# A change to a kernel

A Trainium2 kernel in Tile for eight cores. Each change is traced through the code before it is run; then its result is given, and at the end why.

## The inputs

From the reference program:

~~~python
D_MODEL = 2048
BATCH = 1
SEQ = 128
DEPTH = 2
DEC_BATCH = 1
DEC_SEQ = 128
PAST_LEN = 128
GRID_W = 64
A_WIDTH = 1024
A_HEADS = 8
A_DK = A_WIDTH // A_HEADS
A_DV = A_WIDTH // A_HEADS
B_WIDTH = 1024
B_GROUPS = 4
B_CHUNK = 128
C_GROUPS = 4
SCAN_CHUNK = 64
D_FF = 5632
CONV_W = 3
N_HGRN_LAYERS = (DEPTH + 1) // 2
IN_WIDTH_0 = 5 * A_WIDTH + 2 * B_WIDTH
IN_SPLITS = (A_WIDTH, 2 * A_WIDTH, 3 * A_WIDTH, 4 * A_WIDTH, 5 * A_WIDTH, 5 * A_WIDTH + B_WIDTH)
EPS = 1e-6
kernel_name = 'hybrid_hgrn2_gmlp_fnet_convffn_diffusion_step'
_first_inputs = setup_float32
_narrow_inputs = setup_float32
~~~

The reference program's inputs, by name, type and shape, before any split over the cores:

~~~text
x_prompt: bfloat16 [1, 128, 2048]
x_sample: bfloat16 [1, 128, 2048]
state_l0_hgrn: bfloat16 [1, 2, 8, 128, 128]
c: bfloat16 [1, 2048]
c_ctx: bfloat16 [2048]
mod_w_0: bfloat16 [2048, 12288]
mod_b_0: bfloat16 [12288]
norm1_0: bfloat16 [2048]
w_in_0: bfloat16 [2048, 7168]
hgrn_lb: bfloat16 [2, 2, 1024]
hgrn_gnorm_0: bfloat16 [128]
gmlp_vnorm_0: bfloat16 [1024]
gmlp_ws_0: bfloat16 [4, 128, 128]
gmlp_bs_0: bfloat16 [4, 128]
w_out_0: bfloat16 [2048, 2048]
norm2_0: bfloat16 [2048]
ffn_up_0: bfloat16 [2048, 11264]
ffn_conv_w_0: bfloat16 [3, 11264]
ffn_conv_b_0: bfloat16 [11264]
ffn_down_0: bfloat16 [5632, 2048]
mod_w_1: bfloat16 [2048, 12288]
mod_b_1: bfloat16 [12288]
norm1_1: bfloat16 [2048]
w_out_1: bfloat16 [2048, 2048]
norm2_1: bfloat16 [2048]
ffn_up_1: bfloat16 [2048, 11264]
ffn_conv_w_1: bfloat16 [3, 11264]
ffn_conv_b_1: bfloat16 [11264]
ffn_down_1: bfloat16 [5632, 2048]
final_norm: bfloat16 [2048]
~~~

## The kernel

This version passes the check below. Parts that the changes do not touch are left out, as marked.

~~~python
import numpy as np
import ml_dtypes
from concourse import mybir
import concourse.bass as bass
BF = mybir.dt.bfloat16
F = mybir.dt.float32
U16 = mybir.dt.uint16
AF = mybir.ActivationFunctionType
ALU = mybir.AluOpType
EPS = 1e-6
GROUPS = [list(range(8))]
def input_shard_spec():
    every = ("core_a", "core_b", "hbm")
    return {"w_in_0": (None, every), "x_prompt": (None, None, every), "x_sample": (None, None, every)}
def _tables():
    f = np.arange(512, dtype=np.float64)
    ang = 2 * np.pi * np.outer(f, f) / 512.0
    cc, ss = np.cos(ang) / 16.0, np.sin(ang) / 16.0
    dd = np.stack([np.concatenate([cc[:, h * 256:(h + 1) * 256], ss[:, h * 256:(h + 1) * 256]], axis=1) for h in range(2)])
    n = np.arange(128, dtype=np.float64)
    an = 2 * np.pi * np.outer(n, n) / 128.0
    sq = np.concatenate([np.cos(an) / 16.0, -np.sin(an) / 16.0], axis=1)
# ... lines 23 to 29 left out
    b = ml_dtypes.bfloat16
    return dd.astype(b), np.concatenate([sq, np.eye(128), mf, mb], axis=1).astype(b), pm
def kernel(tc, ins, outs):
    nc = tc.nc
# ... lines 34 to 41 left out
    NG = 4
    from contextlib import ExitStack
    with ExitStack() as st:
# ... lines 45 to 54 left out
        def throttle(ins, n):
            hist.append((ins, n))
            room, j = 1200000, len(hist) - 1
            while j >= 0 and room >= hist[j][1]:
                room -= hist[j][1]
                j -= 1
            if j >= 0:
                tc.add_manual_dep(ins.ins, hist[j][0].ins.name, mybir.DependencyInfo(mybir.DependencyClass.Sync, mybir.DependencyReason.DATA), reason="dma depth")
        def wtile(side=False):
            if side:
                return wp2[0].tile([128, 4096], BF, name="v", tag="v")
            return wp.tile([128, 4096], BF, name="w", tag="w")
        def psA():
            return pa.tile([128, 512], F, name="acc", tag="acc")
        def psS():
            return pb.tile([128, 512], F, name="sm", tag="sm")
        def psT():
            return pb.tile([128, 1024], BF, name="smt", tag="sm")
        def bc_mid(ap, n):
            return ap.unsqueeze(1).to_broadcast([ap.shape[0], n, ap.shape[1]])
        ones = cp.tile([128, 1], BF, name="ones")
        v.memset(ones[:], 1.0)
        onesb = cp.tile([128, 128], BF, name="onesb")
        v.memset(onesb[:], 1.0)
        onesf = cp.tile([128, 128], F, name="onesf")
        v.memset(onesf[:], 1.0)
        mhalf = cp.tile([128, 1], F, name="mhalf")
        v.memset(mhalf[:], -0.5)
        identf = cp.tile([128, 128], F, name="identf")
        rst = cp.tile([128, 4, 33], F, name="rst")
        v.memset(rst[:], 0.0)
        v.memset(rst[:, :, 0:1], 1.0)
        fx = [ka.tile([128, 2, 4, 33], F, name=f"fx{t}") for t in range(2)]
        for t in range(2):
            v.memset(fx[t][:, 0, :, 32:33], 0.0)
            v.memset(fx[t][:, 1, :, 0:1], 0.0)
        rowsE = cp.tile([128, 128], BF, name="rowsE")
        rowsA = cp.tile([128, 128], BF, name="rowsA")
        rowsB = cp.tile([128, 128], BF, name="rowsB")
        g.memset(rowsE[:], 0.0)
        g.memset(rowsA[:], 0.0)
        g.memset(rowsB[:], 0.0)
        sct = [cp.tile([128, 2, 64], BF, name=f"sct{t}") for t in range(2)]
        vz = [cp.tile([128, 2, 128], BF, name=f"vz{t}") for t in range(2)]
        msg = [ka.tile([128, 8, 128], BF, name=f"msg{t}") for t in range(2)]
        for t in range(2):
            g.memset(msg[t][:], 0.0)
            g.memset(sct[t][:], 0.0)
            g.memset(vz[t][:], 0.0)
        wd5 = cp.tile([128, 2048], BF, name="wd5")
        g.memset(wd5[64:128, :], 0.0)
        act_ = [cp.tile([128, 6, 128], BF, name=f"act{t}") for t in range(2)]
        for t in range(2):
            g.memset(act_[t][64:128, 5, :], 0.0)
        small = []
        def load(out, in_):
            throttle(sp.dma_start(out=out, in_=in_), 2 * int(np.prod(out.shape)))
            if small:
                o, i = small.pop(0)
                sp.dma_start(out=o, in_=i)
        win = ins["w_in_0"]
        win0 = wtile()[:].rearrange("p (k c) -> p k c", c=256)
        win0s = win[:, 0:256].rearrange("(k p) c -> p k c", p=128)
        craw = cp.tile([128, 2, 16], BF, name="craw")
        sp.dma_start(out=craw[:, 0, :], in_=ins["c_ctx"][:].rearrange("(p k) -> p k", k=16))
        sp.dma_start(out=craw[:, 1, :], in_=ins["c"][0, :].rearrange("(p k) -> p k", k=16))
        xin = [ins["x_prompt"][0], ins["x_sample"][0]]
        xo = [cp.tile([128, 256], BF, name=f"xo{t}") for t in range(2)]
        for t in range(2):
            sp.dma_start(out=xo[t][:], in_=xin[t][:, :])
        load(win0[:, 0:4, :], win0s[:, 0:4, :])
        pid = sp.partition_id()
        consts = cp.tile([128, 512], BF, name="consts")
        sp.dma_start(out=consts[:], in_=const_d[:, :])
        v.tensor_copy(identf[:], consts[:, 256:384])
        seqC, seqS = consts[:, 0:128], consts[:, 128:256]
        ident = consts[:, 256:384]
        modw = [ins["mod_w_0"], ins["mod_w_1"]]
        def load_mod(l, j, side=False):
            w = wtile(side)
            wv = w[:].rearrange("p (k c) -> p k c", c=256)
            src = modw[l][:, bass.ds(pid * 256 + j * 2048, 256)].rearrange("(p k) c -> p k c", k=16)
            for h in range(NG):
                n = 16 // NG
                load(wv[:, n * h:n * h + n, :], src[:, n * h:n * h + n, :])
            return wv
        wm_sc = load_mod(0, 1)
        sp.dma_start(out=rowsE[0:12, :], in_=ins["mod_b_0"][:].rearrange("(j c) -> j c", j=6)[:, bass.ds(pid * 256, 256)].rearrange("j (a c) -> j a c", a=2))
        sp.dma_start(out=rowsE[12:14, :], in_=ins["norm1_0"][bass.ds(pid * 256, 256)].rearrange("(a c) -> a c", a=2))
        wm_sh = load_mod(0, 0)
        def row(tile, r0, src, n):
            small.append((tile[r0:r0 + n, :], src))
        row(rowsA, 34, ins["hgrn_lb"][:, :, bass.ds(pid * 128, 128)], 4)
        row(rowsA, 38, ins["hgrn_gnorm_0"][:].unsqueeze(0), 1)
        row(rowsA, 39, ins["gmlp_vnorm_0"][bass.ds(pid * 128, 128)].unsqueeze(0), 1)
        wsr = cp.tile([128, 128], BF, name="wsr")
        small.append((wsr[:], ins["gmlp_ws_0"][bass.ds(pid // 2, 1), :, :].rearrange("a p q -> (a p) q")))
        bsB = cp.tile([128, 128], BF, name="bsB")
        small.append((bsB[:], ins["gmlp_bs_0"][bass.ds(pid // 2, 1), :].to_broadcast([128, 128])))
        pm = cp.tile([128, 8], F, name="pm")
        small.append((pm[:], pm_d[bass.ds(pid, 1), :].to_broadcast([128, 8])))
        st0 = cp.tile([128, 2, 128], BF, name="st0")
        small.append((st0[:], ins["state_l0_hgrn"][0, :, bass.ds(pid, 1), :, :].rearrange("d a k v -> k (d a) v")))
        for i, nm in enumerate(["norm2_0", "norm1_1", "norm2_1", "final_norm"]):
            row(rowsA, 26 + 2 * i, ins[nm][bass.ds(pid * 256, 256)].rearrange("(a c) -> a c", a=2), 2)
        row(rowsA, 12, ins["mod_b_1"][:].rearrange("(j c) -> j c", j=6)[:, bass.ds(pid * 256, 256)].rearrange("j (a c) -> j a c", a=2), 12)
        for l in range(2):
            cw, cb = ins[f"ffn_conv_w_{l}"], ins[f"ffn_conv_b_{l}"]
            b0 = 44 * l
            for h in range(2):
                o = 5632 * h
                row(rowsB, b0 + 15 * h, cw[:, bass.ds(pid * 704 + o, 640)].rearrange("t (i c) -> t i c", c=128), 15)
# ... lines 167 to 169 left out
        vdst = [k1.tile([128, 8, 1], F, name=f"vdst{t}") for t in range(2)]
        adst = [[k1.tile([128, 2080], BF, name=f"adst{t}{i}") for i in range(3)] for t in range(2)]
        stdst = k1.tile([128, 8, 256], BF, name="stdst")
        allo = [stdst[:]] + [x[:] for x in vdst + adst[0] + adst[1]]
        cc = st.enter_context(tc.collective(replica_groups=GROUPS, shared_outs=allo, sems=29))
        semi = [0]
        def slots(tile, n):
            return tile[:, 0:8 * n].rearrange("p (r f) -> p r f", f=n)
        def bcast(dst, src, repeat=None, rearrange=None):
            sem = cc.sems[semi[0]]
            semi[0] += 1
            inc = cc.remote_dma_broadcast_einops(dst, src, remote_sem=sem, repeat=repeat, rearrange=rearrange)
            cc.wait_inc(sem, inc, acquire=[dst])
        def rsqrt(out, in_, scale):
            v.tensor_scalar(out, in_, scale, EPS, op0=ALU.mult, op1=ALU.add)
            g.tensor_tensor(out, out, mhalf[:], op=ALU.pow)
        sc = cp.tile([128, 2, 16], BF, name="sc")
        s.activation(sc[:], craw[:], AF.Silu)
        def columns(rt, nm):
            p = psT()
            pe.transpose(p[:, 0:128], rt[:], ident)
            c = cp.tile([128, 128], F, name=nm)
            v.tensor_copy(c[:], p[:, 0:128])
            return c
        colE = columns(rowsE, "colE")
        modv = [cp.tile([128, 12, 2], F, name=f"modv{l}") for l in range(2)]
        svec = [[cp.tile([128, 2, 2], F, name=f"svec{l}{i}") for i in range(2)] for l in range(2)]
        pay = [[[cp.tile([128, 260], BF, name=f"pay{t}{l}{i}") for i in range(2)] for l in range(2)] for t in range(2)]
        def mod_mm(l, j, wv):
            p = psS()
            for ct in range(2):
                for k in range(16):
                    pe.matmul(p[:, 2 * ct:2 * ct + 2], wv[:, k, ct * 128:(ct + 1) * 128], sc[:, :, k], start=k == 0, stop=k == 15)
            mb = colE[:, 2 * j:2 * j + 2] if l == 0 else colA[:, 12 + 2 * j:14 + 2 * j]
            mv = modv[l][:, 2 * j:2 * j + 2, :]
            v.tensor_tensor(mv, p[:, 0:4].rearrange("p (a b) -> p a b", b=2), mb.unsqueeze(2).to_broadcast([128, 2, 2]), op=ALU.add)
            if j in (1, 4):
                i = j // 4
                nw = colE[:, 12:14] if l + i == 0 else colA[:, 24 + 4 * l + 2 * i:26 + 4 * l + 2 * i]
                v.scalar_tensor_tensor(svec[l][i][:], mv, 1.0, nw.unsqueeze(2).to_broadcast([128, 2, 2]), op0=ALU.add, op1=ALU.mult)
            if j in (0, 3):
                for t in range(2):
                    v.tensor_copy(pay[t][l][j // 3][:, 0:258].rearrange("p (a b) -> p a b", b=129)[:, :, 128], mv[:, :, t])
        mod_mm(0, 1, wm_sc)
        mod_mm(0, 0, wm_sh)
        def residual(l, j, t, p, x, xn=None, cts=(0, 1)):
            if xn is None:
                xn = kr.tile([128, 2, 128], F, name="xr", tag=f"xr{t}", bufs=2)
            for ct in cts:
                v.scalar_tensor_tensor(xn[:, ct, :], p[:, ct * 128:(ct + 1) * 128], modv[l][:, 2 * j + ct, t:t + 1], x[:, ct, :], op0=ALU.mult, op1=ALU.add)
            return xn
        def squares(x, sqx=None, cts=(0, 1)):
            if sqx is None:
                sqx = kr.tile([128, 2, 128], BF, name="sqx", tag="sqx", bufs=3)
            s.activation(sqx[:, cts[0]:cts[-1] + 1, :], x[:, cts[0]:cts[-1] + 1, :], AF.Square)
            return sqx
        def send_ss(sqx, out):
            pss = psS()
            for ct in range(2):
                pe.matmul(pss[:, 0:1], sqx[:, ct, :], ones[:], start=ct == 0, stop=ct == 1)
            v.tensor_copy(out[:, 0:1], pss[:, 0:1])
            v.tensor_tensor(out[:, 1:2], pss[:, 0:1], out[:, 0:1], op=ALU.subtract)
        def payload(l, i, t, x, sqx=None, cts=(0, 1)):
            pl = pay[t][l][i]
            sqx = squares(x, sqx, cts)
            for ct in cts:
                v.tensor_scalar(pl[:, ct * 129:ct * 129 + 128], x[:, ct, :], svec[l][i][:, ct, t:t + 1], None, op0=ALU.mult)
            return sqx
        def send(l, i, t, sqx, dst):
            pl = pay[t][l][i]
            send_ss(sqx, pl[:, 258:260])
            bcast(slots(dst, 260), pl[:], repeat="R p f -> S p R f")
        def row_scale(dst, n):
            rq = kr.tile([128, 1], F, name="rq", tag="rq")
            v.reduce_sum(rq[:], slots(dst, n)[:, :, n - 2:n], axis=mybir.AxisListType.XY)
            rsqrt(rq[:], rq[:], 1.0 / 2048)
            return rq
        def hx_tile(dst, k, n=129):
            return slots(dst, 260)[:, k // 2, (k % 2) * 129:(k % 2) * 129 + n]
        def scales(rq):
            dg = kr.tile([128, 128], F, name="dg", tag="dg")
            v.tensor_scalar(dg[:], identf[:], rq[:], None, op0=ALU.mult)
            pr = psS()
            pe.matmul(pr[:, 0:128], onesf[:], dg[:], start=True, stop=True)
            rb = kr.tile([128, 128], F, name="rb", tag="rb")
            s.copy(rb[:], pr[:, 0:128])
            return rb
        x0T = []
        for t in range(2):
            p = psT()
            for k in range(2):
                pe.transpose(p[:, k * 128:(k + 1) * 128], xo[t][:, k * 128:(k + 1) * 128], ident)
            x0 = cp.tile([128, 2, 128], F, name=f"x0T{t}")
            v.tensor_copy(x0[:].rearrange("p a b -> p (a b)"), p[:, 0:256])
            x0T.append(x0)
        for t in range(2):
            send(0, 0, t, payload(0, 0, t, x0T[t]), adst[t][1])
        def load_wo(l):
            w = wtile(l == 1)
            wv = w[:].rearrange("p (k c) -> p k c", c=256)
            src = ins[f"w_out_{l}"][:, bass.ds(pid * 256, 256)].rearrange("(k p) c -> p k c", p=128)
            for h in range(NG):
                n = 16 // NG
                load(wv[:, n * h:n * h + n, :], src[:, n * h:n * h + n, :])
            return wv
        def load_up(l):
            up = ins[f"ffn_up_{l}"]
            wA = []
            for h in range(2):
                w = wtile()
                wv = w[:].rearrange("p (k c) -> p k c", c=256)
                src = up[:, bass.ds(pid * 704 + 5632 * h, 256)].rearrange("(k p) c -> p k c", p=128)
                for q_ in range(NG):
                    n = 16 // NG
                    load(wv[:, n * q_:n * q_ + n, :], src[:, n * q_:n * q_ + n, :])
                wA.append(wv)
            wB = []
            for q_ in range(4):
                w = wtile()
                wv = w[:, 0:3584].rearrange("p (k h c) -> p k h c", h=2, c=448)
                for h in range(2):
                    src = up[:, bass.ds(pid * 704 + 5632 * h + 256, 448)].rearrange("(k p) c -> p k c", p=128)
                    for z in range(2):
                        load(wv[:, 2 * z:2 * z + 2, h, :], src[:, 4 * q_ + 2 * z:4 * q_ + 2 * z + 2, :])
                wB.append(wv)
            return wA, wB
        wblk = []
        for o, n in ((0, 2), (2, 2)):
            wv = wtile()[:].rearrange("p (k c) -> p k c", c=256) if o else win0
            src = win[:, o * 128:o * 128 + 256].rearrange("(k p) c -> p k c", p=128)
            for h in range(0 if o else 1, NG):
                m = 16 // NG
                load(wv[:, m * h:m * h + m, :], src[:, m * h:m * h + m, :])
            for i in range(2):
                wblk.append([wv[:, k, i * 128:(i + 1) * 128] for k in range(16)])
        wc = []
        src = win[:, 512:896].rearrange("(k p) c -> p k c", p=128)
        for q_ in range(2):
            w = wtile()
            wv = w[:, 0:3072].rearrange("p (k c) -> p k c", c=384)
            for h in range(2):
                load(wv[:, 4 * h:4 * h + 4, :], src[:, 8 * q_ + 4 * h:8 * q_ + 4 * h + 4, :])
            wc.append(wv)
        for i in range(3):
            wblk.append([wc[k // 8][:, k % 8, i * 128:(i + 1) * 128] for k in range(16)])
        rcv = [slots(adst[t][2], 128) for t in range(2)]
        mixw = [load_mod(0, j) for j in (2, 4, 3)] + [load_wo(0)]
        wts0 = load_up(0)
        E_ = mybir.EngineType
        st.enter_context(tc.manual_schedule(engines={E_.PE, E_.DVE, E_.Activation, E_.Pool}))
        rbs = [None, None]
        def evac(t, grp, p):
            rb = rbs[t]
            n = len(grp)
            pv = p[:, 0:129 * n].rearrange("p (i c) -> p i c", c=129)
            wsh = kp.tile([128, 3], F, name="wsh", tag="wsh")
            v.tensor_copy(wsh[:, 0:n], pv[:, :, 128])
            pu = kp.tile([128, 3, 128], F, name="pu", tag="pu")
            v.tensor_tensor(pu[:, 0:n, :], pv[:, :, 0:128], bc_mid(rb[:], n), op=ALU.mult)
            for j, i in enumerate(grp):
                if j == 0 or (t == 0 and j == 1 and n == 3):
                    v.tensor_scalar(msg[t][:, bass.ds((vpid * 7 + i) % 8, 1), :], pu[:, j:j + 1, :], wsh[:, j:j + 1], None, op0=ALU.add)
                else:
                    s.activation(msg[t][:, bass.ds((spid * 7 + i) % 8, 1), :], pu[:, j:j + 1, :], AF.Identity, bias=wsh[:, j:j + 1])
        def small_vectors():
            colA = columns(rowsA, "colA")
            p = psT()
            pe.transpose(p[:, 0:128], wsr[:], ident)
            wsT = cp.tile([128, 128], BF, name="wsT")
            v.tensor_copy(wsT[:], p[:, 0:128])
            lb4 = colA[:, 34:38].rearrange("p (d l) -> p d l", l=2)
            lbd = cp.tile([128, 2], F, name="lbd")
            v.tensor_tensor(lbd[:].unsqueeze(2), lb4[:, :, 0:1], lb4[:, :, 1:2], op=ALU.subtract)
            s.activation(lbd[:], lbd[:], AF.Tanh, scale=0.5)
            lb = [cp.tile([128, 2], F, name=f"lb{i}") for i in range(3)]
# ... lines 345 to 347 left out
            gn5 = cp.tile([128, 2], F, name="gn5")
# ... lines 349 to 353 left out
        def proj(t, gi, chunks):
            grp = blocks[gi]
            if chunks[0] == 0:
                pt_[t, gi] = psA()
            for ch in chunks:
                for j, i in enumerate(grp):
                    for k in range(4 * ch, 4 * ch + 4):
                        pe.matmul(pt_[t, gi][:, j * 129:(j + 1) * 129], wblk[i][k], hx_tile(adst[t][1], k), start=k == 0 and j == 0, stop=k == 15 and j == len(grp) - 1)
        def send_msg(t):
            bcast(rcv[t], msg[t][:].rearrange("p s c -> p (s c)"), rearrange="R p (S c) -> S p R c")
# ... lines 364 to 383 left out
        def typ(t, b, pr):
            return rcv[t][:, bass.ds((pr + (b + 1)) // 8 + b, 1), :]
        def sub(tile, off, dims):
            a = tile[:]
            return bass.AP(tensor=a.tensor, offset=a.offset + off, ap=[list(a.ap[0])] + dims)
        def cut_(tile, off, ds, cs):
            return sub(tile, off, [[ds, 2], [cs, 2], [1, 32]])
        first = (0, 1)
        abt, fsb_ = [None, None], [None]
        def gla(t):
            FX = fx[t]
            E = kp.tile([128, 2, 128], F, name="E", tag="E")
            for i, b in enumerate((1, 2)):
                s.activation(E[:, i:i + 1, :], typ(t, b, spid), AF.Tanh, scale=0.5)
            iv = kp.tile([128, 2, 128], BF, name="iv", tag="iv")
# ... lines 399 to 405 left out
            KK = kp.tile([128, 2, 128], F, name="KK", tag="KK")
            for d in range(2):
                v.tensor_scalar(sub(FX, d * 66, [[33, 2], [133, 2], [1, 32]]), E[:, d, :].rearrange("p (c h t) -> p c h t", h=2, c=2), lbo[:, d:d + 1], lbt[:, d:d + 1], op0=ALU.mult, op1=ALU.add)
            xg = kp.tile([128, 2, 128], F, name="xg", tag="xg")
            s.copy(xg[:, 0, :], pv[:, 128:256])
            s.copy(xg[:, 1:2, :], typ(t, 5, spid))
            x2 = kp.tile([128, 2, 128], F, name="x2", tag="x2")
            s.activation(x2[:], xg[:], AF.Square)
            s.activation(x2[:], x2[:], AF.Identity, scale=0.044715, bias=onesf[:, 0:1])
            yield
            g.tensor_tensor(x2[:], x2[:], xg[:], op=ALU.mult)
            for d in range(2):
                s.activation(KK[:, d, :], E[:, d, :], AF.Identity, scale=lbn[:, d:d + 1], bias=lbo[:, d:d + 1])
            q = kp.tile([128, 128], F, name="q", tag="q")
# ... lines 420 to 422 left out
            H = kp.tile([128, 2, 4, 33], F, name="H", tag="H")
# ... lines 424 to 426 left out
            R = kp.tile([128, 2, 4, 33], F, name="R", tag="R")
            v.tensor_scalar(R[:], H[:], 1e-37, None, op0=ALU.max)
            K = kp.tile([128, 2, 128], BF, name="K", tag="K")
            Q = kp.tile([128, 2, 128], BF, name="Q", tag="Q")
# ... lines 431 to 437 left out
            gl = kp.tile([128, 2, 128], F, name="gl", tag="gl")
            v.scalar_tensor_tensor(gl[:], x2[:], 1.0, xg[:], op0=ALU.add, op1=ALU.mult)
            V = vz[t]
            for c in range(2):
                s.copy(V[64 * c:64 * c + 64, c, :], pv[64 * c:64 * c + 64, 0:128])
            KT = kp.tile([128, 2, 128], BF, name="KT", tag="KT")
            s.copy(KT[:].rearrange("p a b -> p (a b)"), pk[:, 0:256])
            vss = kp.tile([128, 1], F, name="vss", tag="vss")
            vj = kp.tile([128, 128], F, name="vj", tag="vj")
# ... lines 447 to 452 left out
            SC1 = kp.tile([128, 2, 2], F, name="SC1", tag="SC1")
            v.tensor_tensor(SC1[:].rearrange("p a b -> p (a b)"), H[:, 0, :, 0], H[:, 1, :, 32], op=ALU.mult)
            b2 = kp.tile([128, 2, 2], F, name="b2", tag="b2")
            v.tensor_tensor(b2[:, 0, :], sub(H, 164, [[-65, 2]]), sub(H, 33, [[197, 2]]), op=ALU.mult)
            def dec(i, d, c):
                if i == 1:
                    return SC1[:, d, c:c + 1]
                return H[:, 0, 2 * d + c, 0:1] if (i == 0) == (d == 0) else H[:, 1, 2 * d + c, 32:33]
            sq1 = kp.tile([128, 2, 128], BF, name="sq1", tag="sq1")
            sq0 = kp.tile([128, 2, 128], BF, name="sq0", tag="sq0")
            sx = kp.tile([128, 2, 128], BF, name="sx", tag="sx")
# ... lines 464 to 471 left out
            for d in range(2):
                if t == 1:
                    pe.matmul(kvr[:, d, first[d], :], KT[:, d, :], V[:, first[d], :], start=True, stop=True)
                else:
                    pe.matmul(kvr[:, d, :, :], KT[:, d, :], V[:], start=True, stop=True)
            for d in range(2):
                for c in range(2):
                    for hf in range(2):
                        j0 = 64 * c + 32 * hf
                        full = hf == d
                        i0 = 0 if full else 32 * hf
                        n = 64 if full else 32
                        pe.matmul(psc[j0:j0 + 32, 64 * d + i0:64 * d + i0 + n], K[:, d, j0:j0 + 32], Q[:, d, 64 * c + i0:64 * c + i0 + n], start=True, stop=True, tile_position=(0, j0))
            for d in range(2):
                if t == 0:
                    v.tensor_scalar(sq1[:, d, :], kvr[:, d, first[d], :], b2[:, 0, d:d + 1], None, op0=ALU.mult)
                else:
                    v.scalar_tensor_tensor(sq1[:, d, :], kvr[:, d, first[d], :], b2[:, 0, d:d + 1], sx[:, d, :], op0=ALU.mult, op1=ALU.add)
            v.copy_predicated(sct[t][:].rearrange("p d i -> p (d i)"), consts[:, 384:512].bitcast(U16), psc[:, 0:128])
            sg = kp.tile([128, 128], F, name="sg", tag="sg")
# ... lines 492 to 504 left out
            sqo = kp.tile([128, 128], BF, name="sqo", tag="sqo")
# ... lines 506 to 508 left out
            to = kp.tile([128, 128], F, name="to", tag="to")
            v.scalar_tensor_tensor(to[:], po[:, 0:128], gn5[:, 0:1], sg[:], op0=ALU.mult, op1=ALU.mult)
            yield
            vs2 = kp.tile([128, 1], F, name="vs2", tag="vs2")
            v8 = kp.tile([128, 8], F, name="v8", tag="v8")
            v.scalar_tensor_tensor(v8[:], vdst[t][:].rearrange("p a b -> p (a b)"), 1.0, pm[:], op0=ALU.mult, op1=ALU.mult, accum_out=vs2[:])
            rsqrt(vs2[:], vs2[:], 1.0 / 1024)
            ro = kp.tile([128, 1], F, name="ro", tag="ro")
# ... lines 517 to 519 left out
            vn = kp.tile([128, 128], BF, name="vn", tag="vn")
# ... lines 521 to 523 left out
            do = kp.tile([128, 128], F, name="do", tag="do")
# ... lines 525 to 528 left out
            ab = k1.tile([128, 2, 128], BF, name=f"ab{t}")
            mx = kp.tile([128, 128], F, name="mx", tag="mx")
            v.scalar_tensor_tensor(mx[:], pm_[:, 0:128], gn5[:, 1:2], bsB[:], op0=ALU.mult, op1=ALU.add)
            v.scalar_tensor_tensor(ab[:, 1, :], mx[:], 0.5, gl[:, 1, :], op0=ALU.mult, op1=ALU.mult)
            v.tensor_tensor(ab[:, 0, :], to[:], rs[:, 0:128], op=ALU.mult)
            bcast(slots(adst[t][0], 256), ab[:].rearrange("p a b -> p (a b)"), repeat="R p f -> S p R f")
            if t == 0:
                yield
                fs = kp.tile([128, 2, 128], F, name="fs", tag="fs", bufs=1)
                fsb = k1.tile([128, 2, 128], BF, name="fsb")
                sd = kp.tile([128, 2], F, name="sd", tag="sd")
# ... lines 540 to 544 left out
                fsb_[0] = fsb
        def ag_tile(dst, k):
            return slots(dst, 256)[:, k // 2, (k % 2) * 128:(k % 2) * 128 + 128]
        def out_proj(l, t, wv, dst):
            p = psS()
            for ct in range(2):
                for k in range(16):
                    wk = (k % 2) * 8 + k // 2 if l == 0 else k
                    pe.matmul(p[:, ct * 128:(ct + 1) * 128], wv[:, wk, ct * 128:(ct + 1) * 128], ag_tile(dst, k), start=k == 0, stop=k == 15)
            return p
        def load_down(l):
            dn = ins[f"ffn_down_{l}"]
            wd = []
            for i in range(3):
                if i < 2:
                    w = wtile()
                    wv = w[:].rearrange("p (k c) -> p k c", c=2048)
                else:
                    w = wtile()
                    wv = w[:, 0:2048].unsqueeze(1)
                for k in range(2 if i < 2 else 1):
                    kk = 2 * i + k
                    load(wv[:, k, :], dn[bass.ds(pid * 704 + kk * 128, 128), :])
                    wd.append(wv[:, k, :])
            load(wd5[0:64, :], dn[bass.ds(pid * 704 + 640, 64), :])
            wd.append(wd5[:])
            return wd
        def up_steps(l, t, wts, dst):
            wA, wB = wts
            act = act_[t]
            base = 44 * l
            r = 1 if t == 0 else 2
            T = 128 // r
            ps_ = {}
            def lhs(half, tile, k):
                if tile < 2:
                    return wA[half][:, k, tile * 128:(tile + 1) * 128]
                return wB[k // 4][:, k % 4, half, (tile - 2) * 128:(tile - 1) * 128]
            def col(kind, half, tile):
                if tile == 5:
                    c = base + (30 + kind if kind < 3 else 43)
                else:
                    c = base + (15 * half + kind * 5 + tile if kind < 3 else 33 + 5 * half + tile)
                return colB[:, c:c + 1]
            def groups(gi):
                return [(0, gi), (1, gi)] + ([(2, 5)] if gi == 2 else [])
            def step(gi, sel=None):
                grp = groups(gi)
                if not sel:
                    ps_[gi] = psA()
                p = ps_[gi]
                for i, (half, tile) in enumerate(grp):
                    if sel is not None and i != sel:
                        continue
                    for k in range(16):
                        if half == 2:
                            for h in range(2):
                                pe.matmul(p[64 * h:64 * h + 64, i * 129:(i + 1) * 129], wB[k // 4][:, k % 4, h, 384:448], hx_tile(dst, k), start=k == 0, stop=k == 15)
                        else:
                            pe.matmul(p[:, i * 129:(i + 1) * 129], lhs(half, tile, k), hx_tile(dst, k), start=k == 0, stop=k == 15)
            def scale_a():
                ps_["rq"] = row_scale(dst, 260)
            def scale_b():
                ps_["rb"] = scales(ps_["rq"])
            def evac(gi):
                grp = groups(gi)
                n = len(grp)
                p = ps_[gi]
                cv = kp.tile([128, 3, 128], F, name="cv", tag="cv", bufs=3)
                pv = p[:, 0:129 * n].rearrange("p (i c) -> p i c", c=129)
                wsh = kp.tile([128, 3], F, name="wsh", tag="wsh")
                cb2 = kp.tile([128, 3], F, name="cb2", tag="cb2")
                pu = kp.tile([128, 3, 132], F, name="pu", tag="puF", bufs=3)
                pux = pu[:, :, 0:128 + 2 * r].rearrange("p i (r t) -> p i r t", r=r)
                for a, b in ((0, 1), (1, 2)) if gi == 4 else ((0, n),):
                    v.tensor_copy(wsh[:, a:b], pv[:, a:b, 128])
                    v.tensor_tensor(pux[:, a:b, :, 1:T + 1], pv[:, a:b, 0:128].rearrange("p i (r t) -> p i r t", r=r), bc_mid(ps_["rb"][:], b - a).rearrange("p i (r t) -> p i r t", r=r), op=ALU.mult)
                    for i in range(a, b):
                        half, tile = grp[i]
                        cx = 10 if half == 2 else 5 * half + tile
                        g.tensor_scalar(cb2[:, i:i + 1], wsh[:, i:i + 1], csum[l][:, cx:cx + 1], col(3, half, tile), op0=ALU.mult, op1=ALU.add)
                        g.tensor_scalar(pux[:, i, :, 0:T + 2:T + 1], wsh[:, i:i + 1].unsqueeze(2).to_broadcast([128, r, 2]), -1.0, None, op0=ALU.mult)
                        s.activation(cv[:, i, :].rearrange("p (r t) -> p r t", r=r), pux[:, i, :, 1:T + 1], AF.Identity, scale=col(1, half, tile), bias=cb2[:, i:i + 1])
                ps_[gi] = (grp, pux, cv)
            def taps(gi):
                grp, pux, cv = ps_[gi]
                n = len(grp)
                for tap in (0, 2):
                    for i, (half, tile) in enumerate(grp):
                        orr = cv[:, i, :].rearrange("p (r t) -> p r t", r=r)
                        v.scalar_tensor_tensor(orr, pux[:, i, :, tap:tap + T], col(tap, half, tile), orr, op0=ALU.mult, op1=ALU.add)
                ps_[gi] = parts = [(0, 128, cv[:, 0, :], cv[:, 1, :], act[:, gi, :])]
                if n == 3:
                    parts.append((64, 128, cv[0:64, 2, :], cv[64:128, 2, :], act[0:64, 5, :]))
                for z, (lo, hi, gt, vl, o) in enumerate(parts):
                    e = kp.tile([128, 128], F, name="e", tag="e", bufs=3)
                    s.activation(e[lo:hi, :], gt, AF.Silu)
                    parts[z] = (e[lo:hi, :], vl, o)
            def mults(gi):
                for e, vl, o in ps_[gi]:
                    v.tensor_tensor(o, e, vl, op=ALU.mult)
            def pipe(gi):
                if gi >= 2:
                    mults(gi - 2)
                if gi < 5:
                    evac(gi)
                if gi >= 1:
                    taps(gi - 1)
                if gi == 5:
                    mults(4)
            return act, [lambda sel=None, gi=gi: step(gi, sel) for gi in range(5)], [lambda gi=gi: pipe(gi) for gi in range(6)], (scale_a, scale_b)
        def half(dst, h, n=128):
            return dst[:, 1024 * h:1024 * h + 8 * n].rearrange("p (r f) -> p r f", f=n)
        def down_steps(l, t, wd, act, dst):
            part = k1.tile([128, 2048], BF, name="part", tag=f"part{t}")
            ps_ = {}
            def step(i):
                if i == 0:
                    for b in range(4):
                        ps_[b] = psA()
                for b in range(4):
                    w = wd[i].rearrange("p (s h c) -> p h s c", h=2, c=128)[:, b // 2, 4 * (b % 2):4 * (b % 2) + 4, :]
                    pe.matmul(ps_[b][:], act[:, i, :], w, start=i == 0, stop=i == 4)
            def evac():
                for b in range(4):
                    if b % 2:
                        v.tensor_copy(part[:, 512 * b:512 * b + 512], ps_[b][:])
                        h = b // 2
                        bcast(half(dst, h), part[:, 1024 * h:1024 * h + 1024], rearrange="R p (S c) -> S p R c")
                    else:
                        s.copy(part[:, 512 * b:512 * b + 512], ps_[b][:])
            return [lambda i=i: step(i) for i in (0, 1, 2, 5, 3, 4)], evac
        def ffn_sum(l, t, dst, x, xn, h):
            p = psS()
            for R in range(8):
                pe.matmul(p[:, 128 * h:128 * h + 128], half(dst, h)[:, R, :], ident, start=R == 0, stop=R == 7)
            return residual(l, 5, t, p, x, xn, (h,))
        def fourier_a(t, src):
            hg = kp.tile([128, 2, 2, 129], BF, name="hg", tag="hg")
            v.tensor_copy(hg[:].rearrange("p a b c -> p a (b c)"), slots(src, 260)[:, bass.ds(vpid // 2 * 2, 2), 0:258])
            rq = row_scale(src, 260)
            py = psS()
            for k in range(4):
# ... lines 688 to 692 left out
            sz = kp.tile([128, 2], F, name="sz", tag="sz")
            v.tensor_scalar(sz[:], pz[:, 0:2], 8.0, None, op0=ALU.mult)
            y = kp.tile([128, 512], BF, name="y", tag="y")
            s.activation(y[:], py[:], AF.Identity, scale=rq[:])
            return y, sz
        def fourier_b(t, y, sz, dst):
            pf = psS()
            for ct in range(2):
                pe.matmul(pf[:, ct * 128:(ct + 1) * 128], y[:, ct * 128:(ct + 1) * 128], seqC, start=True, stop=False)
                pe.matmul(pf[:, ct * 128:(ct + 1) * 128], y[:, 256 + ct * 128:256 + (ct + 1) * 128], seqS, start=False, stop=True)
            ft = kp.tile([128, 2, 128], BF, name="ft", tag="ft")
            pfv = pf[:, 0:256].rearrange("p (a b) -> p a b", b=128)
            v.tensor_copy(ft[:], pfv)
            v.tensor_tensor(ft[:, :, 0], pfv[:, :, 0], sz[:], op=ALU.add)
            bcast(slots(dst, 256), ft[:].rearrange("p a b -> p (a b)"), repeat="R p f -> S p R f")
        def last(t):
            src, dst = adst[t][0], adst[t][1]
            xg, xw, ps_, sx_ = [], [], [], [None]
            gw = kp.tile([128, 2], F, name="gw", tag=f"gw{t}", bufs=1)
            xn = kp.tile([128, 2, 128], F, name="xnf", tag=f"xnf{t}", bufs=1)
            def l0():
                fwv = colA[:, 32:34]
                v.tensor_tensor(gw[:], modv[1][:, 10:12, t], fwv, op=ALU.mult)
                xw.append(kp.tile([128, 2, 128], F, name="xw", tag=f"xw{t}", bufs=1))
                v.tensor_tensor(xw[0][:], x[t][:], fwv.unsqueeze(2).to_broadcast([128, 2, 128]), op=ALU.mult)
            def scaled(h):
                xf = kp.tile([128, 128], BF, name="xf", tag=f"xf{t}")
                v.scalar_tensor_tensor(xf[:], ps_[h][:, 0:128], gw[:, h:h + 1], xw[0][:, h, :], op0=ALU.mult, op1=ALU.add)
                pt = psT()
                pe.transpose(pt[:, 0:128], xf[:], ident)
                xg.append(kp.tile([128, 128 + 2 * h], BF, name="xgo", tag=f"xgo{h}"))
                return pt
            def plain(h):
                v.scalar_tensor_tensor(xn[:, h, :], ps_[h][:, 0:128], modv[1][:, 10 + h, t:t + 1], x[t][:, h, :], op0=ALU.mult, op1=ALU.add)
                sx_[0] = squares(xn, sx_[0], (h,))
            def sums(h):
                ps_.append(psS())
                for R in range(8):
                    pe.matmul(ps_[h][:, 0:128], half(src, h)[:, R, :], ident, start=R == 0, stop=R == 7)
            def l1():
                sums(0)
                sums(1)
            def l2():
                pt = scaled(0)
                plain(0)
                v.tensor_copy(xg[0][:], pt[:, 0:128])
                bcast(half(dst, 0, 128), xg[0][:], repeat="R p f -> S p R f")
            def l2b():
                plain(1)
                pss = psS()
                for ct in range(2):
                    pe.matmul(pss[:, 0:1], sx_[0][:, ct, :], ones[:], start=ct == 0, stop=ct == 1)
                pt = scaled(1)
                v.tensor_copy(xg[1][:, 128:129], pss[:, 0:1])
                v.tensor_tensor(xg[1][:, 129:130], pss[:, 0:1], xg[1][:, 128:129], op=ALU.subtract)
                v.tensor_copy(xg[1][:, 0:128], pt[:, 0:128])
                bcast(half(dst, 1, 130), xg[1][:], repeat="R p f -> S p R f")
            def l3():
                rq = kr.tile([128, 1], F, name="rq", tag="rq")
                v.reduce_sum(rq[:], half(dst, 1, 130)[:, :, 128:130], axis=mybir.AxisListType.XY)
                rsqrt(rq[:], rq[:], 1.0 / 2048)
                yo = k1.tile([128, 8, 2, 128], BF, name="yo", tag=f"part{t}")
                for q_ in range(2):
                    r4 = slice(4 * q_, 4 * q_ + 4)
                    for h in range(2):
                        v.tensor_scalar(yo[:, r4, h, :], half(dst, h, 128 + 2 * h)[:, r4, 0:128], rq[:], None, op0=ALU.mult)
                    sp.dma_start(out=outs[t][0, :, 1024 * q_:1024 * q_ + 1024], in_=yo[:, r4, :, :].rearrange("p a b c -> p (a b c)"))
            return l1, l2, l2b, lambda: None, l3, l0
        x = [None, None]
        tmp = {}
        gs = [gla(0), gla(1)]
        def out1(t):
            tmp[t] = out_proj(0, t, mixw[3], adst[t][0])
        def out1b(t):
            x[t] = residual(0, 2, t, tmp[t], x0T[t])
            tmp[t] = payload(0, 1, t, x[t])
        def out2(t):
            send(0, 1, t, tmp[t], adst[t][1])
        def mixers(order):
            for a in order:
                if a in mixj:
                    mod_mm(0, a, mixj[a])
                else:
                    next(gs[a - 10], None)
        mixj = {2: mixw[0], 4: mixw[1], 3: mixw[2]}
        mixers((10, 10, 2, 10, 10, 10, 10, 10, 10, 10, 11, 10, 4, 11, 11, 3))
        out1(0)
        mixers((11, 11))
        out1b(0)
        mixers((11,))
        out2(0)
        mixers((11, 11, 11, 11, 10))
        sa.close()
        k1 = st.enter_context(tc.sbuf_pool(name="kb", bufs=1, reuse_waits="tile"))
        kp = st.enter_context(tc.sbuf_pool(name="kpb", bufs=2, reuse_waits="tile"))
        wp2.append(st.enter_context(tc.sbuf_pool(name="wp2", bufs=W2, reuse_waits="tile")))
        while small:
            o, i = small.pop(0)
            sp.dma_start(out=o, in_=i)
        colB = columns(rowsB, "colB")
        csum = []
        for l in range(2):
            ct_ = cp.tile([128, 11], F, name=f"csum{l}")
# ... lines 796 to 803 left out
        def run(steps):
            for f_ in steps:
                f_()
# ... lines 807 to 811 left out
        dft = k1.tile([128, 4, 512], BF, name="dft")
        load(dft[:], dft_d[bass.ds(pid % 2, 1), :, :].rearrange("a (k p) f -> p (a k) f", p=128))
        m1[2] = load_mod(1, 2, True)
        wo1 = load_wo(1)
        m1[4] = load_mod(1, 4, True)
        m1[3] = load_mod(1, 3, True)
        def chain(t):
            a, b, c = adst[t][0], adst[t][1], adst[t][2]
            xn = [None]
            def c1(h):
                xn[0] = ffn_sum(0, t, c, x[t], xn[0], h)
                tmp[t] = payload(1, 0, t, xn[0], tmp[t] if h else None, (h,))
                if h:
                    x[t] = xn[0]
            def c2():
                send(1, 0, t, tmp[t], a)
            def c3():
                tmp[t] = fourier_a(t, a)
            def c4():
                fourier_b(t, *tmp[t], b)
            def c5():
                x[t] = residual(1, 2, t, out_proj(1, t, wo1, b), x[t])
                tmp[t] = payload(1, 1, t, x[t])
            def c6():
                send(1, 1, t, tmp[t], c)
            return lambda: c1(0), lambda: c1(1), c2, c3, c4, c5, c6
        def m(j):
            return lambda: mod_mm(1, j, m1[j])
        def states():
            bcast(stdst[:], fsb_[0][:].rearrange("p a b -> p (a b)"), repeat="R p f -> S p R f")
        def store_states():
            for d in range(2):
                sp.dma_start(out=outs[2][0, d].rearrange("r k v -> k r v"), in_=stdst[:].rearrange("p r (d v) -> p r d v", d=2)[:, :, d, :])
        ap, uP, eP, sP = up_steps(0, 0, wts0, adst[0][1])
        as_, uS, eS, sS = up_steps(0, 1, wts0, adst[1][1])
        dP, fP = down_steps(0, 0, wd0, ap, adst[0][2])
        dS, fS = down_steps(0, 1, wd0, as_, adst[1][2])
        c = chain(0)
        def part_(f_, n):
            return lambda: f_(n)
        run([sP[0], uP[0], sP[1], part_(uP[1], 0), lambda: out1(1), lambda: out1b(1), eP[0], part_(uP[1], 1), lambda: out2(1), eP[1], uP[2], eP[2], uP[3], eP[3], sS[0], uP[4], eP[4],
             dP[0], dP[1], part_(uS[0], 0), dP[2], dP[3], eP[5], dP[4], dP[5], fP, lambda: mod_mm(0, 5, w05), m(1), part_(uS[0], 1), m(0)])
        run([part_(uS[1], 0), c[0], c[1], sS[1], part_(uS[1], 1), c[2], eS[0], eS[1], m(2), part_(uS[2], 0), part_(uS[2], 1), c[3], part_(uS[2], 2), c[4], eS[2], m(4), uS[3], c[5], m(3), part_(uS[4], 0), c[6], eS[3], part_(uS[4], 1), eS[4],
             dS[0], dS[1], dS[2], dS[3], eS[5], dS[4], dS[5], fS])
        wts1 = load_up(1)
        wd1 = load_down(1)
        m1[5] = load_mod(1, 5, True)
        ap, uP, eP, sP = up_steps(1, 0, wts1, adst[0][2])
        as_, uS, eS, sS = up_steps(1, 1, wts1, adst[1][2])
        dP, fP = down_steps(1, 0, wd1, ap, adst[0][0])
        dS, fS = down_steps(1, 1, wd1, as_, adst[1][0])
        c = chain(1)
        f0, f1 = last(0), last(1)
        fw = [f0[5], f1[5]]
        run([sP[0], uP[0], sP[1], part_(uP[1], 0), c[0], c[1], part_(uP[1], 1), c[2], eP[0], eP[1], uP[2], c[3], part_(uP[3], 0), c[4], eP[2],
             part_(uP[3], 1), eP[3], uP[4], dP[0], dP[1], eP[4], c[5], dP[2], dP[3], c[6], eP[5], dP[4], dP[5], fP, m(5), fw[0], fw[1],
             sS[0], uS[0], sS[1], eS[0], uS[1], eS[1], f0[0], f0[1], uS[2], f0[2], eS[2], states, uS[3], eS[3], uS[4], eS[4],
             dS[0], dS[1], dS[2], dS[3], eS[5], dS[4], dS[5], fS, f1[0], f1[1], f1[2], f0[4]])
        store_states()
        f1[4]()
~~~

## The check

Each version is built for the chip and then run in the instruction-level simulator with its race detector on. The run must end, and the outputs must be finite and agree with the reference within bounds. A version can fail by a data race, a semaphore race, a deadlock, NaN or inf, wrong values, a read of memory that it has not written, or a refusal by the build. The simulator fills memory that was never written with NaN and refuses most reads of bytes that still belong to an earlier tile. Tile gives a tile its slot at its first write; tiles of one tag take their slots in the order in which the code first writes them, while other ready work may be reordered; a deadlock over slots is found when the kernel is built.

## Change 1, to the kernel above

~~~diff
--- before.py
+++ after.py
@@ -122,7 +122,8 @@
         xo = [cp.tile([128, 256], BF, name=f"xo{t}") for t in range(2)]
         for t in range(2):
             sp.dma_start(out=xo[t][:], in_=xin[t][:, :])
-        load(win0[:, 0:4, :], win0s[:, 0:4, :])
+        for h in range(2):
+            throttle(s.dma_start(out=win0[:, 4 * h:4 * h + 4, :], in_=win0s[:, 4 * h:4 * h + 4, :]), 262144)
         pid = sp.partition_id()
         consts = cp.tile([128, 512], BF, name="consts")
         sp.dma_start(out=consts[:], in_=const_d[:, :])
@@ -227,8 +228,7 @@
             pss = psS()
             for ct in range(2):
                 pe.matmul(pss[:, 0:1], sqx[:, ct, :], ones[:], start=ct == 0, stop=ct == 1)
-            v.tensor_copy(out[:, 0:1], pss[:, 0:1])
-            v.tensor_tensor(out[:, 1:2], pss[:, 0:1], out[:, 0:1], op=ALU.subtract)
+            v.tensor_copy(out.bitcast(F), pss[:, 0:1])
         def payload(l, i, t, x, sqx=None, cts=(0, 1)):
             pl = pay[t][l][i]
             sqx = squares(x, sqx, cts)
@@ -241,7 +241,7 @@
             bcast(slots(dst, 260), pl[:], repeat="R p f -> S p R f")
         def row_scale(dst, n):
             rq = kr.tile([128, 1], F, name="rq", tag="rq")
-            v.reduce_sum(rq[:], slots(dst, n)[:, :, n - 2:n], axis=mybir.AxisListType.XY)
+            v.reduce_sum(rq[:], slots(dst, n)[:, :, n - 2:n].bitcast(F), axis=mybir.AxisListType.XY)
             rsqrt(rq[:], rq[:], 1.0 / 2048)
             return rq
         def hx_tile(dst, k, n=129):
@@ -297,7 +297,7 @@
         for o, n in ((0, 2), (2, 2)):
             wv = wtile()[:].rearrange("p (k c) -> p k c", c=256) if o else win0
             src = win[:, o * 128:o * 128 + 256].rearrange("(k p) c -> p k c", p=128)
-            for h in range(0 if o else 1, NG):
+            for h in range(0 if o else 2, NG):
                 m = 16 // NG
                 load(wv[:, m * h:m * h + m, :], src[:, m * h:m * h + m, :])
             for i in range(2):
@@ -735,21 +735,20 @@
             def l2():
                 pt = scaled(0)
                 plain(0)
+                plain(1)
                 v.tensor_copy(xg[0][:], pt[:, 0:128])
                 bcast(half(dst, 0, 128), xg[0][:], repeat="R p f -> S p R f")
             def l2b():
-                plain(1)
                 pss = psS()
                 for ct in range(2):
                     pe.matmul(pss[:, 0:1], sx_[0][:, ct, :], ones[:], start=ct == 0, stop=ct == 1)
                 pt = scaled(1)
-                v.tensor_copy(xg[1][:, 128:129], pss[:, 0:1])
-                v.tensor_tensor(xg[1][:, 129:130], pss[:, 0:1], xg[1][:, 128:129], op=ALU.subtract)
+                v.tensor_copy(xg[1][:, 128:130].bitcast(F), pss[:, 0:1])
                 v.tensor_copy(xg[1][:, 0:128], pt[:, 0:128])
                 bcast(half(dst, 1, 130), xg[1][:], repeat="R p f -> S p R f")
             def l3():
                 rq = kr.tile([128, 1], F, name="rq", tag="rq")
-                v.reduce_sum(rq[:], half(dst, 1, 130)[:, :, 128:130], axis=mybir.AxisListType.XY)
+                v.reduce_sum(rq[:], half(dst, 1, 130)[:, :, 128:130].bitcast(F), axis=mybir.AxisListType.XY)
                 rsqrt(rq[:], rq[:], 1.0 / 2048)
                 yo = k1.tile([128, 8, 2, 128], BF, name="yo", tag=f"part{t}")
                 for q_ in range(2):
@@ -864,7 +863,7 @@
         f0, f1 = last(0), last(1)
         fw = [f0[5], f1[5]]
         run([sP[0], uP[0], sP[1], part_(uP[1], 0), c[0], c[1], part_(uP[1], 1), c[2], eP[0], eP[1], uP[2], c[3], part_(uP[3], 0), c[4], eP[2],
-             part_(uP[3], 1), eP[3], uP[4], dP[0], dP[1], eP[4], c[5], dP[2], dP[3], c[6], eP[5], dP[4], dP[5], fP, m(5), fw[0], fw[1],
+             part_(uP[3], 1), eP[3], uP[4], dP[0], dP[1], eP[4], c[5], dP[2], c[6], eP[5], dP[3], dP[4], dP[5], fP, m(5), fw[0], fw[1],
              sS[0], uS[0], sS[1], eS[0], uS[1], eS[1], f0[0], f0[1], uS[2], f0[2], eS[2], states, uS[3], eS[3], uS[4], eS[4],
              dS[0], dS[1], dS[2], dS[3], eS[5], dS[4], dS[5], fS, f1[0], f1[1], f1[2], f0[4]])
         store_states()
~~~

### Trace

1. Hunks, in order.
 - (a) The single `load(win0[:, 0:4, :], ...)` becomes two `s.dma_start` calls of k-chunks 0:4 and 4:8, each passed to `throttle` with 262144. They touch the `w`-tag tile `win0` and `hist`.
 - (b) `send_ss` writes one fp32 word over the last two bf16 columns of a `pay` tile.
 - (c) `row_scale` reads that word as fp32 from an `adst` tile.
 - (d) The later win0 loop starts at `h=2`.
 - (e) In `last`, `plain(1)` moves from `l2b` to `l2`. The last payload and `l3` also use one fp32 word, in `xg[1]` and `half(dst, 1, 130)`.
 - (f) In layer 1, `dP[3]` moves behind `c[6], eP[5]`.

2. Hunks a and d: is each chunk of win0 written exactly once, with the right rows? `win0` is [128, 16, 256].
 - h=0 writes 0:4 and h=1 writes 4:8 from the same k ranges of `win0s`. The later loop with m=4 writes 8:12 at h=2 and 12:16 at h=3.
 - `src` for o=0 is `win[:, 0:256]` rearranged the same way, so 16 of 16 chunks come from one layout. For o=2 the loop still starts at 0.

3. Is the throttle number right, and can its edge point backwards? One chunk is 128·4·256·2 = 262144 bytes, which is what `load` would compute.
 - `hist` starts empty unless an omitted line adds to it. Two entries sum to 524288, under 1200000, so neither gets an edge. Later edges lead from a newer DMA to an older one, hence no cycle.
 - The two DMAs wait on no compute, since win0 is the first `w` tile in the printed code. The Trainium skill's DMA page allows a plain copy from ACT as HWDGE. Completion is not FIFO across issuing engines, but Tile gives the matmuls waits on each writer of the tile.

4. `load` also pops one entry of `small`. Does one call fewer lose a small transfer?
 - The removed first call ran while `small = []`, so it popped nothing. The skipped h=1 call popped one entry.
 - Calls left before the mixers are 2+4+4 for the wblk and wc loads, 12 for three `load_mod`, 4 for `load_wo`, and 8+16 for `load_up`, which is 50. The entries that `small_vectors` and `gla` need (rowsA, wsr, bsB, pm, st0, norms, mod_b_1) are the first 12 printed appends. They go out within the first 12 pops. Any rest is drained by `while small:` before `colB`. Nothing is lost.

5. Hunk b: is `out.bitcast(F)` a legal operand? `out` is `pl[:, 258:260]`, at byte 516 of a 520-byte row. 516/4 = 129 and 520/4 = 130, both whole. The AP becomes [128, 1] fp32.
 - SBUF tiles are padded to 32 bytes per partition, so the base is aligned to 4. `v.tensor_copy` takes one fp32 PSUM input and writes SBUF fp32, which VectorE may do.

6. Does the reader see the same word? The broadcast moves `pl[:]` as bf16 with source and destination both BF, so no cast takes place and the bytes survive.
 - `slots(dst, 260)[:, :, 258:260]` has steps 2080, 260, 1. As fp32 these are 1040, 130, 1, with offset 129 and shape [128, 8, 1]. Rank 0 reads word 129, rank 3 word 519, rank 7 word 1039, the last of 1040.
 - `reduce_sum` over XY adds eight fp32 values into `rq`. The old code added eight head-plus-remainder pairs. The new total is at least as exact, and the accumulator is fp32.

7. Does anything still read columns 258:260 as bf16? The low half of an fp32 can look like a bf16 NaN.
 - `hx_tile` ends at 129+129 = 258, exclusive. `fourier_a` copies `0:258` in its printed line; its omitted lines are not judged. `row_scale` is the only printed arithmetic reader of the word.
 - The DMA itself passes the halves as bf16. The DMA page describes a plain copy as memcpy; the Trainium skill does not say how a checker treats a NaN-like half in transit. Those bytes were written, so they are not unwritten memory. A small doubt remains.

8. The same question for `xg[1]` in hunk e. The h=1 tile is [128, 130] BF, with row 260 bytes and column 128 at byte 256. Both divide by 4.
 - On the receiving side, `half(dst, 1, 130)` covers columns 1024 to 2063 of 2080. Its word offset is (1024+128)/2 = 576 and its step 65. For rank 7 the word is 576+455 = 1031, within 1040.
 - `l3` takes `0:128` for `yo` and the word for `rq`; no column is both. All 130 columns of `xg[1]` are filled before its `bcast`.

9. Moving `plain(1)`: are its operands ready, and can the new order lock an engine? It reads `ps_[1]`, made in `l1` by `sums(1)`, which PE issues before the transpose of `scaled(0)`. DVE therefore waits only for earlier PE work.
 - It writes `xn[:, 1, :]`, then ACT squares that into the second half of the existing `sx_[0]`. `ps_[1]` is still read by `scaled(1)` in `l2b`, so its `sm` slot has the same last user as before. The order of `psS`/`psT` allocations is unchanged.

10. Can `sqx` be recycled between `l2` and `l2b`? For t=0 only `uS[2]` lies between, and it uses `psA` with no `squares`. For t=1, `f1[1]` and `f1[2]` are adjacent. Both halves of `sx_[0]` are therefore written before the two matmuls of `pss`.

11. Hunk f: which act slices does each step need? The list is `(0, 1, 2, 5, 3, 4)`, so `dP[3]` is step 5, `dP[4]` step 3 and `dP[5]` step 4.
 - Slice 5 is written by `mults(2)` in `eP[4]`, ahead of all these. Slices 3 and 4 come from `mults(3)` and `mults(4)` in `eP[5]`, still ahead of `dP[4]`. Start stays at 0 and stop stays at 4, last.

12. Does `c[6]` inside the open accumulation disturb it? The four groups hold `psA` tiles, and `c[6]` takes `psS`. Two live tiles never share a bank, so its `start` cannot clear their bits.
 - PE at `c[6]` waits for ACT's squares of `c[5]`, which depend on `out_proj`, already issued. `eP[5]` on DVE follows the copy of `pss` and needs no PE instruction behind it. No cycle forms. Step 5 reads slice 5 later, and nothing overwrites it before then.

13. Semaphores: `semi` advances once per `bcast`. Hunk f moves only a matmul step, and hunk e keeps one broadcast in `l2` and one in `l2b`. The sequence of sems and destinations is unchanged.

14. Weighing: no printed line yields a fault. The riskiest new access is the fp32 word carried through a bf16 broadcast. It closes on `slots(dst, n)[:, :, n - 2:n].bitcast(F)`, which reads back the same aligned four bytes, while `hx_tile` stops at column 258. What remains is an unseen check of NaN-like bf16 halves in transit. The forecast is a pass.

Verdict before the run: it passes the check (chance of passing: 83 in 100).

### Result

The version produced NaN or inf.

~~~text
concourse.bass_interp.WorkerFailure: Worker process crashed during simulation: 6 (exit code 1)
Worker 6 raised bass_rust.NonfiniteError: pay100_223 has 1 nan elements, 0.0030048076923076925%
~~~

## Trying a fix

The message counts 1 NaN in `pay100_223` on worker 6; 0.0030048% is 1/33280, and 128·260 = 33280, so a whole `pay` tile was judged as bf16. Step 7 left this open as a doubt. `v.tensor_copy(out.bitcast(F), pss[:, 0:1])` set it off: the low half of a finite fp32 sum is arbitrary mantissa bits, and bits 14 to 7 all ones make a bf16 NaN or inf. `send` then broadcasts `pl[:]` as bf16; this whole-tile read is the likely place. A repair must type the transfer so that the word stays one number. As fp32, each word's exponent comes from its odd column, which is finite bf16 data or the sum's own top half. `xg[1]` has the same slip in `l2b`.

~~~diff
--- before.py
+++ after.py
@@ -239,5 +239,5 @@
             pl = pay[t][l][i]
             send_ss(sqx, pl[:, 258:260])
-            bcast(slots(dst, 260), pl[:], repeat="R p f -> S p R f")
+            bcast(slots(dst, 260).bitcast(F), pl[:].bitcast(F), repeat="R p f -> S p R f")
         def row_scale(dst, n):
             rq = kr.tile([128, 1], F, name="rq", tag="rq")
@@ -746,5 +746,5 @@
                 v.tensor_copy(xg[1][:, 128:130].bitcast(F), pss[:, 0:1])
                 v.tensor_copy(xg[1][:, 0:128], pt[:, 0:128])
-                bcast(half(dst, 1, 130), xg[1][:], repeat="R p f -> S p R f")
+                bcast(half(dst, 1, 130).bitcast(F), xg[1][:].bitcast(F), repeat="R p f -> S p R f")
             def l3():
                 rq = kr.tile([128, 1], F, name="rq", tag="rq")
~~~

The rows become 130 and 65 fp32 words at even bf16 offsets, with the same bytes, semaphores and counts. A NaN in the sum still shows at the transfer, and one in an even column shows when the matmuls read it as bf16. The risks are that the broadcast or its `acquire` refuses a retyped destination, or that the finite test follows the tile's own dtype. A fault in the moved steps may also have been hidden. Chance of passing: 66 in 100.

The patched version passed the check.

The run bears out that both sends may be retyped and that nothing else in change 1 fails the check. The transfers carry the same bytes, so the patch quiets the check rather than changing the program; it was not run on a chip. The retyping of `xg[1]` was not tested alone. It gives up the transfer's bf16 test of even columns. "A repair must type the transfer" is too strict: the bf16 head and remainder of the kernel before the change also pass, at the price of undoing that part of it. "shows when the matmuls read it" misses `l3` and `fourier_a`, where VectorE reads.

## Why change 1 failed

What decides the case is the dtype under which the finite test reads an element: the passing run bears out that the operand's view counts at the transfer, not the tile's own dtype. Of 65536 low halves, 254 read as a bf16 NaN, about one word in 258 if the bits are roughly even, and each tile has 128 such words. Before the change the two columns held a bf16 head and a bf16 remainder, each a finite bf16 value of its own.

On a chip the sum would arrive intact, because the skill's DMA page makes an ordinary copy a memcpy and BF to BF needs no cast; only the checker objects.

The trace in hindsight. Step 7 went wrong. It saw that "The low half of an fp32 can look like a bf16 NaN", then met it with "Those bytes were written, so they are not unwritten memory" and left only a small doubt. That answers a different failure. The check, as printed, also fails a version for NaN or inf, and `pl[:]` is a BF operand that includes column 258.

The odds were never counted. Eight `pay` tiles and two `xg[1]` tiles per core, on eight cores, carry 80·128 = 10240 such words; at 254/65536 about 40 would be NaN-like if the low bits are roughly even. A small doubt was in fact a near certainty under a check of bf16 operands.

Step 6 holds that the bytes survive, which the patched version relies on, but that does not make them finite as bf16. Step 14 is false where it says "no printed line yields a fault": the fp32 write in `send_ss` and the bf16 `bcast` of the same tile are both printed.

To carry over. When a change packs an fp32 word into two columns of a bf16 tile, check every instruction that still reads those columns as bf16, transfers included, and count how many low halves can carry an all-ones exponent. A sound memcpy does not satisfy a simulator that rejects nonfinite elements by the operand's dtype.
